# A change to a kernel

A Trainium2 kernel in raw Bass. Each change is traced through the code before it is run; then its result is given, and at the end why.

## The inputs

From the reference program:

~~~python
D_MODEL = 1024
BATCH = 1
SEQ = 512
DEPTH = 1
DEC_BATCH = 8
DEC_SEQ = 1
PAST_LEN = 4096
PAGE_SIZE = 128
D_MIX = D_MODEL
C_CONV = D_MIX // 2
C_SSM = D_MIX - C_CONV
CONV_WIDTH = 31
SSM_GROUP = 16
SSM_GROUPS = C_SSM // SSM_GROUP
SSM_STATE = 64
PEER_HEADS = 8
N_KEYS = 128
N_EXPERTS = N_KEYS * N_KEYS
PEER_TOPK = 16
D_KEY = 128
PEER_BLOCK = 128
EPS = 1e-6
DT_MIN = 1e-3
DT_MAX = 1e-1
kernel_name = "hybrid_conv_s5_peer_adaln_step"
~~~

The reference program's inputs, by name, type and shape:

~~~text
x_prompt: float32 [1, 512, 1024]
x_sample: float32 [8, 1, 1024]
state_conv: float32 [1, 8, 30, 512]
state_ssm_re: float32 [1, 8, 32, 64]
state_ssm_im: float32 [1, 8, 32, 64]
c_prompt: float32 [1, 1024]
c_sample: float32 [8, 1024]
norm1_g: float32 [1, 1024]
norm2_g: float32 [1, 1024]
w_ada: float32 [1, 1024, 6144]
b_ada: float32 [1, 6144]
w_in: float32 [1, 1024, 1536]
conv_w: float32 [1, 31, 512]
conv_b: float32 [1, 512]
conv_ln_g: float32 [1, 512]
conv_ln_b: float32 [1, 512]
ssm_lambda_re: float32 [1, 32, 64]
ssm_lambda_im: float32 [1, 32, 64]
ssm_log_dt: float32 [1, 32]
ssm_b_re: float32 [1, 32, 64, 16]
ssm_b_im: float32 [1, 32, 64, 16]
ssm_c_re: float32 [1, 32, 16, 64]
ssm_c_im: float32 [1, 32, 16, 64]
ssm_d: float32 [1, 512]
ssm_w_glu: float32 [1, 512, 512]
w_out: float32 [1, 1024, 1024]
peer_w_q: float32 [1, 1024, 1024]
peer_keys: float32 [1, 8, 2, 128, 64]
peer_u: float32 [1, 16384, 1024]
peer_v: float32 [1, 16384, 1024]
final_norm_g: float32 [1024]
w_ada_final: float32 [1024, 2048]
b_ada_final: float32 [2048]
~~~

## The kernel

This version passes the check below. Parts that the changes do not touch are left out, as marked.

~~~python
from contextlib import ExitStack
import concourse.bass as bass
from concourse import mybir
F32 = mybir.dt.float32
F32R = mybir.dt.float32r
U32 = mybir.dt.uint32
I32 = mybir.dt.int32
ALU = mybir.AluOpType
ACT = mybir.ActivationFunctionType
AX = mybir.AxisListType
P = 128
D = 1024
KD = D // P
TP, TS = 512, 8
T = TP + TS
L = 8
NC = TP // L
HALVES = ((0, TP // 2), (TP // 2, T))
CC = 512
CT = CC // P
CW = 31
SG, SQ, SN = 32, 16, 64
ST = SG * SN // P
# ... lines 24 to 27 left out
TILES = ((0, 128), (128, 256), (256, 384), (384, 452), (452, 520))
NTT = len(TILES)
EPS = 1e-6
NRAW = 4
RAW = 1024
# ... lines 33 to 70 left out
def ada(pair, first, last):
    return [("ada", PAIR * pair + KD * c + q) for q in range(first, last) for c in range(2)]
# ... lines 73 to 82 stand in the diff
FSP = {_kind: [STREAM[_n][0] for _n in SPLIT].index(_kind) for _kind in ("in", "out", "q")}
assert NSP % 2 == 0
assert NPRE % NRAW == 0
FIRST = {}
for _n, (_kind, _f) in enumerate(STREAM):
    FIRST.setdefault(_kind, _n)
def after(eng, sem, value):
    if isinstance(value, int) and value <= 0:
        return
    eng.wait_ge(sem, value)
def build(nc, dr, out):
    with ExitStack() as base:
        def sb(stack, name, shape, dt=F32):
            return stack.enter_context(nc.sbuf_tensor(name, shape, dt))
        def sem(name):
            return base.enter_context(nc.semaphore(name))
# ... lines 99 to 101 left out
        ud = nc.dram_tensor("u_shuffle", [SG, SQ, L, NC], F32, kind="Internal").ap()
# ... lines 103 to 109 left out
        ident = sb(base, "ident", [P, P])
# ... lines 111 to 117 left out
        ps = base.enter_context(nc.psum_tensor("ps", [P, 8, 512], F32))
        with ExitStack() as s5:
            with ExitStack() as lo_:
                h1lo = sb(lo_, "h1_lo", [P, KD, T], F32R)
                mixlo = sb(lo_, "mixin_lo", [P, KD, T], F32R)
            h1 = sb(s5, "h1", [P, KD, T])
            mixin = sb(s5, "mixin", [P, KD, T])
            uT = sb(s5, "uT", [P, CT, T])
            FO = sb(s5, "FO", [P, 2, ST, L, SQ])
            with ExitStack() as sp_:
                hlm = sb(sp_, "hlm", [P, 2, 2, RAW], F32R)
                rhi = sb(sp_, "rows_hi", [P, KD, T], F32R)
            ET = sb(s5, "ET", [P, 2, ST, P])
# ... lines 131 to 133 left out
            U = sb(s5, "U", [P, SG, NC + 2 * TS])
# ... lines 135 to 164 left out
        Ysb = ET[0:NC + TS, :, :, :].rearrange("p a t n -> p (a t n)").rearrange(
            "p (t i m) -> p t i m", t=CT, i=L)
        yT = h1[:, 0:CT, :]
# ... lines 168 to 173 left out
        with ExitStack() as tk:
            hl = sb(tk, "hl", [P, 2, 2, RAW], F32R)
# ... lines 176 to 182 left out
            with ExitStack() as tp:
                h2 = sb(tp, "h2", [P, 2, KD, T], F32R)
# ... lines 185 to 226 left out
        s_gw = sem("glu_weights_loaded")
# ... lines 228 to 240 left out
        s_ade = sem("modulation_rows_copied")
        s_adt = sem("modulations_transposed")
        s_mods = sem("modulations_ready")
        s_win = sem("input_projection_ready")
# ... lines 245 to 259 left out
        s_Ve = sem("chunk_inputs_copied")
# ... lines 261 to 265 left out
        s_z = sem("gelu_y_ready")
# ... lines 267 to 273 left out
        s_cpj = sem("conv_partial_sums_joined")
# ... lines 275 to 277 left out
        s_hcm = sem("conv_rows_ready")
        s_h1s = sem("h1_samples_split_hi")
        s_h1l = sem("h1_split_lo")
        s_rh = sem("rows_split_hi")
# ... lines 282 to 286 left out
        s_q = sem("query_product_ready")
        s_qe = sem("queries_copied")
        s_sc = sem("scores_ready")
        s_scd = sem("scores_half_copied")
# ... lines 291 to 334 left out
        def in_bank(w):
            return 2 * ((w + 2) % 3)
# ... lines 337 to 342 stand in the diff
                eng.wait_ge(s_wlo, 2 * n + halves)
            else:
# ... lines 345 to 365 left out
        def natural(rows):
            return rows.rearrange("p (c i) -> p i c", i=L)
# ... lines 368 to 373 left out
        def _(sp):
            def load(n):
                kind, f = STREAM[n]
                if n >= NRAW:
                    sp.wait_ge(*USED[n - NRAW])
                sp.dma_start(raw[:, n % NRAW, :], dr["w_" + kind][f]).then_inc(s_raw[n % NRAW], 16)
            sp.dma_start(par[:], dr["par"]).then_inc(s_par, 16)
            sp.dma_start(cT[:], dr["cT"]).then_inc(s_c, 16)
            for n in range(NRAW):
                load(n)
            for k in range(KD):
                sp.dma_start(x[:, k, :], dr["x"][:, k]).then_inc(s_xl, 16)
            for name, t in (("bm", bm[:]), ("cm", cm[:]), ("bada", bada[:]), ("ngain", ngain[:])):
                sp.dma_start(t, dr[name]).then_inc(s_small, 16)
            for n in range(NRAW, NPRE):
                if n == FIRST["in"] + NRAW:
                    for name, t in (("cw", cw[:]), ("cvec", cvec[:]), ("h0", h0[:])):
# ... lines 391 to 400 stand in the diff
                    sp.dma_start(keys[:], dr["keys"]).then_inc(s_keys, 16)
            for m in range(NRAW):
                sp.wait_ge(*USED[NPRE - NRAW + m])
                sp.dma_start(raw[:, m, :], dr["u"][m]).then_inc(s_raw[m], 16)
            def peer_tile(n):
                sp.dma_start(raw[:, n % NRAW, :], dr["u"][n] if n < NK else dr["v"][n - NK])\
                    .then_inc(s_raw[n % NRAW], 16)
            def v_rows(n):
                b, q = divmod(n, KD)
                dst = vrd.rearrange("(i n) d -> i n d", n=NK)[:, b * JB:(b + 1) * JB, q * P:(q + 1) * P]
                sp.dma_start(dst, dr["v"][n].rearrange("p (j d) -> p j d", d=P)).then_inc(s_vrow, 16)
            def load_gates(b):
                sp.dma_start(GBP[b % 2][:, :, :, :].rearrange("p k j t -> p (k j t)"),
                             gpd[b].rearrange("p k n -> p (k n)")).then_inc(s_gl[b % 2], 16)
            def load_act(j):
                sp.dma_start(hring[:, j % 4, :], hd[j][:, 0:ND]).then_inc(s_hl[j % 4], 16)
            stored = 0
            for m in range(NK):
                sp.wait_ge(s_wlo, 2 * (m + 1))
                peer_tile(m + NRAW)
                sp.wait_ge(s_act, NTT + m + 1)
                sp.dma_start(hd[m], actr[:, m % HR, :]).then_inc(s_hst[m % HR], 16)
                for n in range(9 * m // 8, min(9 * (m + 1) // 8, NK)):
                    v_rows(n)
                while GBLK * (stored + 1) <= tokens_before(m):
                    sp.wait_ge(s_gev, SELC + GPB * (stored + 1))
                    sp.dma_start(gpd[:, :, stored, :].rearrange("b p n -> p b n"),
# ... lines 428 to 430 left out
                if m == PRE:
                    for i in range(HR):
                        sp.wait_ge(s_hst[i], 16 * (m // HR))
                    for i in range(2):
                        sp.wait_ge(s_gst[i], 16 * ((NGS + 1 - i) // 2))
# ... lines 436 to 441 left out
                for j in H_AT.get(m - PRE, ()):
                    sp.wait_ge(s_w, j - 3)
                    load_act(j)
            for i in range(HR):
                sp.wait_ge(s_hst[i], 16 * NK // HR)
            for mm in range(NK):
                n = NK + mm
                if n + NRAW < 2 * NK:
                    lows_ready(sp, n, 2)
                    peer_tile(n + NRAW)
                if mm + 12 < NK:
                    sp.wait_ge(s_w, mm + JB + 1)
                    load_act(mm + 12)
                b = mm // JB
                if mm == 0:
                    sp.wait_ge(s_w, JB)
                    load_gates(2)
                if mm % JB == JB - 1 and b + 3 < NB:
                    sp.wait_ge(s_w, JB * (b + 2))
                    load_gates(b + 3)
            sp.wait_ge(s_hs, 3 * (KD + 1))
            for k in range(KD):
                sp.wait_ge(s_h, 2 * KD + k + 1)
                sp.dma_start(out["y"][:, k], yo[:, k, :]).then_inc(s_out, 16)
            sp.wait_ge(s_out, 16 * KD)
        @block.gpsimd
        def _(pool):
# ... lines 469 to 475 left out
            pool.memset(ident[:], 0.0)
            pool.memset(XR[:, :, L:2 * L - 1, :], 0.0)
            pool.memset(XI[:, :, L:2 * L - 1, :], 0.0)
            pool.memset(Cbd[:], 0.0)
            pool.memset(U[:, :, NC:NC + 2 * TS], 0.0)
# ... lines 481 to 483 left out
            pool.affine_select(out=ident[:], in_=ident[:], compare_op=ALU.not_equal, fill=1.0,
                               base=0, pattern=[[-1, P]], channel_multiplier=1).then_inc(s_const, 1)
            def split_lo(k, ring):
                pool.wait_ge(s_hi, k + 1)
                pool.tensor_tensor(ring[:, k % 2, 1, :], raw[:, SPLIT[k] % NRAW, :], ring[:, k % 2, 0, :].bitcast(F32),
                                   ALU.subtract).then_inc(s_lo, 1)
            def load_chunk_rows(i):
                if i < L:
                    dst, src = U[i * SQ:(i + 1) * SQ, :, 0:NC], ud[:, :, i, :]
                elif i == L:
                    dst, src = U[0:SQ, :, NC:NC + TS], usd
                else:
                    dst, src = U[P - SQ:P, :, NC + TS:NC + 2 * TS], usd
                pool.dma_start(dst, src.rearrange("g q c -> q g c")).then_inc(s_ul, 16)
            for t in range(CT):
                pool.wait_ge(s_uev, t + 1)
                pool.dma_start(ud.rearrange("(t g) q i c -> t (g q) (i c)", t=CT)[t], uT[:, t, 0:TP]).then_inc(s_ush, 16)
                pool.dma_start(usd.rearrange("(t g) q s -> t (g q) s", t=CT)[t], uT[:, t, TP:T]).then_inc(s_ush, 16)
            pool.wait_ge(s_ush, 16 * 2 * CT)
            pool.wait_ge(s_const, 1)
            for i in range(L + 2):
                load_chunk_rows(i)
            pool.wait_ge(s_hc, CT)
# ... lines 507 to 512 stand in the diff
            for k in range(2, KD):
                split_lo(FSP["out"] + k, hlm)
            def low_half(n, half):
                c = slice(512 * half, 512 * half + 512)
                pool.wait_ge(s_whi, 2 * n + half + 1)
                pool.tensor_tensor(hl[:, n % 2, 1, c], raw[:, n % NRAW, c], hl[:, n % 2, 0, c].bitcast(F32),
                                   ALU.subtract).then_inc(s_wlo, 1)
            def gather_acts(g):
                after(pool, s_wd, g - GA + 1)
# ... lines 522 to 526 left out
            def gather_v(g, c):
                tok = g * NGT + c
                if c == 0:
                    after(pool, s_vd, g - VG + 1)
# ... lines 531 to 533 left out
            for k in range(FSP["q"], NSP):
                split_lo(k, hl)
# ... lines 536 to 555 left out
        def _(act):
# ... lines 557 to 561 left out
            def modulation_rows(pair):
                act.wait_ge(s_mod, PAIR * (pair + 1))
                after(act, s_adt, pair)
                act.activation(adaR[:], ps[:, 6, :], ACT.Copy).then_inc(s_ade, 1)
            def split_hi(k, ring):
                n_ = SPLIT[k] if k < NSP else NPRE + k - NSP
                act.wait_ge(s_raw[n_ % NRAW], 16 * (n_ // NRAW + 1))
                act.activation(ring[:, k % 2, 0, :], raw[:, n_ % NRAW, :], ACT.Copy).then_inc(s_hi, 1)
# ... lines 570 to 581 left out
                                   bias=mods[:, first + k, 0:1]).then_inc(s_h, 1)
            act.wait_ge(s_xl, 16 * KD)
# ... lines 584 to 598 stand in the diff
                split_hi(FSP["in"] + t + 2, hlm)
                for h, (a, b) in enumerate(HALVES):
                    last = act.activation(uT[:, t, a:b], ps[:, in_bank(t) + h, 0:b - a], ACT.Copy)
                last.then_inc(s_uev, 1)
            for t in range(CT):
                for w in (CT + 2 * t, CT + 2 * t + 1):
                    act.wait_ge(s_win, w + 1)
                    if w + 2 < 3 * CT:
                        split_hi(FSP["in"] + w + 2, hlm)
                after(act, s_hc, t)
                for h, (a, b) in enumerate(HALVES):
                    last = act.activation(sq[:, 0, a:b], ps[:, in_bank(CT + 2 * t + 1) + h, 0:b - a], ACT.Sigmoid)
                last.then_inc(s_sig, 1)
            for e in range(20):
                if e == 12:
                    act.wait_ge(s_V, 1)
                    for a in range(2):
                        for b in range(3):
                            t0, t1 = 6 * b, min(6 * b + 6, ST)
                            act.activation(V[:, a, t0:t1, :].rearrange("p t c -> p (t c)"),
                                           ps[:, 3 * a + b, 0:(t1 - t0) * (NC + 2 * TS)], ACT.Copy).then_inc(s_Ve, 1)
                    act.wait_ge(s_cp, 1)
                    for i in range(4):
                        act.activation(csum[:, i, :], ps[:, i, :], ACT.Copy).then_inc(s_cpe, 1)
# ... lines 623 to 632 left out
                act.activation(dst, src, ACT.Copy).then_inc(s_prepe, 1)
            act.wait_ge(s_cpj, 1)
            act.activation(cv[:, CP, 0:TP], ps[:, 7, :], ACT.Identity, bias=cvec[:, 0, CP:CP + 1]).then_inc(s_cve, 1)
            modulation_rows(1)
            def chunk_outputs(e):
# ... lines 638 to 665 stand in the diff
            squares("conv", cv, CT)
            root("conv")
            for t in range(CT):
# ... lines 669 to 674 stand in the diff
                    split_hi(FSP["out"] + k + 2, hlm)
                act.wait_ge(s_x1, k + 1)
# ... lines 677 to 679 left out
                if k == 3:
                    modulation_rows(2)
                if k in (5, 6):
                    split_hi(FSP["q"] + k - 5, hl)
            root("rms2")
            act.wait_ge(s_hs, KD + 1 + 1)
            act.activation(h2[:, 0, :, TP:T], h2f[:, :, TP:T], ACT.Copy).then_inc(s_h2s, 1)
            for k in range(KD):
                act.wait_ge(s_hs, KD + 1 + k + 2)
                act.activation(h2[:, 0, k, 0:TP], h2f[:, k, 0:TP], ACT.Identity,
                               bias=mods[:, SH2 + k, 0:1]).then_inc(s_h, 1)
            def peer_hi(n, half):
# ... lines 692 to 696 left out
                act.activation(hl[:, n % 2, 0, c], raw[:, n % NRAW, c], ACT.Copy).then_inc(s_whi, 1)
            for k in range(KD):
                if k == KD - 1:
                    modulation_rows(3)
                act.wait_ge(s_q, k + 1)
                if k + 2 < KD:
                    split_hi(FSP["q"] + k + 2, hl)
                for h, (a, b) in enumerate(HALVES):
                    last = act.activation(qT[:, k, a:b], ps[:, 2 * (k % 2) + h, 0:b - a], ACT.Copy)
                last.then_inc(s_qe, 1)
# ... lines 707 to 709 left out
            for t in range(NTT):
                act.wait_ge(s_sc, t + 1)
                for q in range(2):
                    part, h4 = divmod(q, 2)
                    last = act.activation(sc[0:size(t), t, 8 * h4 + part:8 * h4 + 8:2, :],
                                          ps[0:size(t), 4 * (1 - t % 2) + q, :].rearrange("p (a n) -> p a n", n=NK), ACT.Copy)
# ... lines 716 to 721 left out
            def activation(m):
                act.wait_ge(s_ph, 2 * (m + 1))
                after(act, s_hst[m % HR], 16 * (m // HR))
                for h, (a, b) in enumerate(HALVES):
                    last = act.activation(actr[:, m % HR, a:b], ps[:, 2 * (m % 2) + h, 0:b - a], ACT.Gelu_apprx_tanh)
                last.then_inc(s_act, 1)
# ... lines 728 to 731 left out
            def gate_copy(g):
# ... lines 733 to 736 left out
                act.activation(stage[:, step % 2, :, 4 * i:4 * i + 4].rearrange("p j t -> p t j"),
                               ps[:, 4 + g % 2, :].rearrange("p (t j) -> p t j", t=4), ACT.Copy).then_inc(s_gev, 1)
            def weighted_hi(j):
# ... lines 740 to 742 left out
                act.activation(WHL[j // JB % 2][:, 0, j % JB, :], wf[:, j % 2, :], ACT.Copy).then_inc(s_wh, 1)
            copied = 0
            for m in range(NK):
# ... lines 746 to 756 left out
                if m == GATE0 - 1:
                    act.wait_ge(s_selp, 1)
                    for kind in range(3):
                        act.activation(selT[:, kind, 0:ND], ps[:, 4 + kind, 0:ND], ACT.Copy).then_inc(s_gev, 1)
                if m == GCH - 3:
                    exponents(TPD, NTT, 2)
                if m == GCH - 1:
                    act.wait_ge(s_selp, 2)
                    act.activation(selT[:, :, ND:T], ps[:, 4:7, 0:NG], ACT.Copy).then_inc(s_gev, 1)
                for j in W_AT.get(m - PRE, ()):
                    weighted_hi(j)
            for mm in range(NK):
# ... lines 769 to 773 left out
                if mm in SET_END:
# ... lines 775 to 777 left out
                    act.activation(gout[:], ps[:, b:b + 2, :].rearrange("p a n -> p (a n)"), ACT.Copy).then_inc(s_go, 1)
# ... lines 779 to 784 left out
        def _(dve):
# ... lines 786 to 871 left out
            def split_lo(k):
                dve.wait_ge(s_hi, k + 1)
                dve.tensor_tensor(hlm[:, k % 2, 1, :], raw[:, SPLIT[k] % NRAW, :], hlm[:, k % 2, 0, :].bitcast(F32),
                                  ALU.subtract).then_inc(s_lo, 1)
            pw, bb = powers(PR, 1), over(Bb)
            dve.wait_ge(s_const, 1)
            dve.tensor_tensor(XR[:, :, 0:L, :], pw[0], bb[0], ALU.mult)
            tt(xt, pw[1], bb[1], ALU.mult)
            tt(XR[:, :, 0:L, :], XR[:, :, 0:L, :], xt, ALU.subtract)
            def modulations(pair):
                dve.wait_ge(s_adt, pair + 1)
                cols = ps[:, 7, :].rearrange("p (j g s) -> p g j s", j=4, g=4)[:, :, :, 0:1 + TS]
                f0 = PAIR * pair
                dve.tensor_tensor(mods[:, f0:f0 + PAIR, :].rearrange("p (g j) s -> p g j s", g=4), cols,
                                  bada[:, f0:f0 + PAIR].rearrange("p (g j o) -> p g j o", g=4, o=1).broadcast_to(
                                      [P, 4, 4, 1 + TS]), ALU.add).then_inc(s_mods, 1)
                dve.wait_ge(s_mods, pair + 1)
# ... lines 889 to 912 left out
            for g2 in range(2):
                rows = slice(64 * g2, 64 * g2 + 64)
                dve.tensor_copy(Cbd[rows, 0, :, g2, :], cm[rows, 0])
                dve.tensor_scalar(Cbd[rows, 1, :, g2, :], cm[rows, 1], -1.0, None, ALU.mult).then_inc(s_Xr, 1)
            mask = k(39)
            link(dve.tensor_reduce(mask, ident[:].rearrange("p (i q) -> p q i", q=SQ), AX.X, ALU.add))
# ... lines 919 to 922 left out
            modulations(0)
            gain(0, SC1)
            def h1_low(q):
                dve.wait_ge(s_h, q + 1)
# ... lines 927 to 935 stand in the diff
            dve.tensor_tensor(h1lo[:, :, TP:T], h1[:, :, TP:T], rhi[:, :, TP:T].bitcast(F32), ALU.subtract)\
                .then_inc(s_h1l, 1)
            for q in range(KD):
                h1_low(q)
            dve.tensor_tensor(XI[:, :, 0:L, :], pw[0], bb[1], ALU.mult)
            split_lo(FSP["in"] + 2)
            tt(xt, pw[1], bb[0], ALU.mult)
            dve.tensor_tensor(XI[:, :, 0:L, :], XI[:, :, 0:L, :], xt, ALU.add).then_inc(s_Xr, 1)
            split_lo(FSP["in"] + 3)
            dve.wait_ge(s_Xr, 3)
            for c in range(4):
                ts = slice(4 * c, 4 * c + 4)
                cmul([FO[:, 0, ts], FO[:, 1, ts]], powers(PW, 1, ts), over(cm, ts), xt[:, ts])
                split_lo(FSP["in"] + 4 + c)
            dve.tensor_scalar(FO[:, 1], FO[:, 1], -1.0, None, ALU.mult).then_inc(s_Fr, 1)
            link(dve.memset(hc[:, :, 0:CW - 1], 0.0))
            def conv_rows(t):
                dve.wait_ge(s_win, CT + 2 * t + 2)
# ... lines 954 to 964 left out
            def conv_taps(count, tiles):
                for _ in range(count):
                    left = [u for u in tiles if taps[u] < CW and u != CP]
                    if not left:
                        return
                    pair = (left[0], left[len(left) - 1])
                    t = pair[1] if pair[0] == latest[0] else pair[0]
                    latest[0] = t
                    w = taps[t]
                    if w == 0:
                        dve.wait_ge(s_hc, t + 1)
                        ins = dve.tensor_scalar(cv[:, t, 0:TP], hc[:, t, 0:TP], cw[:, t, 0:1], cvec[:, 0, t:t + 1],
                                                ALU.mult, ALU.add)
                    else:
                        dve.wait_ge(s_cv, tapped_at[t])
                        ins = dve.scalar_tensor_tensor(cv[:, t, 0:TP], hc[:, t, w:w + TP], cw[:, t, w:w + 1], cv[:, t, 0:TP],
                                                       ALU.mult, ALU.add)
                    ins.then_inc(s_cv, 1)
                    taps[t] += 1
                    tapped_at[t] = sum(taps)
                    tiles_tapped[t] = sum(taps)
            dve.wait_ge(s_late, 16 * NLATE)
            conv_rows(0)
            conv_taps(4, (0,))
            split_lo(FSP["in"] + 8)
            conv_taps(6, (0,))
            split_lo(FSP["in"] + 9)
            conv_rows(1)
            conv_taps(4, (0, 1))
            split_lo(FSP["in"] + 10)
            conv_taps(6, (0, 1))
            split_lo(FSP["in"] + 11)
            dve.wait_ge(s_ush, 16 * 2 * CT)
            link(dve.tensor_reduce(idq, ident[:].rearrange("p (b j) -> p j b", j=CQ), AX.X, ALU.add))
# ... lines 999 to 1002 left out
            conv_taps(10, (0, 1))
# ... lines 1004 to 1008 left out
            for n4 in range(CT):
                lag0 = Kt[:, n4, (L - 1) * SQ:L * SQ]
# ... lines 1011 to 1028 left out
            dve.wait_ge(s_Ve, 6)
            vr, vi = V[:, 0, :, 0:NC], V[:, 1, :, 0:NC]
# ... lines 1031 to 1036 left out
            link(dve.tensor_copy(wt[:], per_state(MAG8, NC)))
            link(dve.memset(wt[:, :, 0:1], 0.0))
# ... lines 1039 to 1045 stand in the diff
            tt(ssp[:, 0, :], V[:, 0, :, NC - 1], wt[:, :, NC - 1], ALU.subtract)
            dve.tensor_tensor(V[:, 1, :, 0:NC], W2[:, 0], R[:, 1], ALU.mult)
            tt(wt[:], W2[:, 1], R[:, 0], ALU.mult)
            tt(S[:, 1, :, 1:NC], V[:, 1, :, 0:NC - 1], wt[:, :, 0:NC - 1], ALU.add)
            dve.tensor_tensor(ssp[:, 1, :], V[:, 1, :, NC - 1], wt[:, :, NC - 1], ALU.add)
            dve.tensor_copy(S[:, :, :, NC:NC + TS], h0[:]).then_inc(s_S, 1)
            def rows_lo(c, done):
# ... lines 1053 to 1066 stand in the diff
            dve.wait_ge(s_stat, STAT["mean"])
            for h, (a, b) in enumerate(HALVES):
                mean = ps[:, 4 + h, 0:b - a].rearrange("p (o n) -> p o n", o=1).broadcast_to([P, CT, b - a])
                last = dve.scalar_tensor_tensor(cv[:, :, a:b], mean, -1.0 / CC, cv[:, :, a:b], ALU.mult, ALU.add)
            last.then_inc(s_cvd, 1)
# ... lines 1072 to 1088 stand in the diff
            def residual(f, first_gate, done):
                q, gate, bank = x[:, f, :], mods[:, first_gate + f, :], 2 * (f % 2)
# ... lines 1091 to 1100 left out
            modulations(2)
# ... lines 1102 to 1104 left out
            def h2_low(q):
                dve.wait_ge(s_h, KD + q + 1)
                dve.scalar_tensor_tensor(h2[:, 1, q, 0:TP], h2f[:, q, 0:TP], mods[:, SH2 + q, 0:1],
                                         h2[:, 0, q, 0:TP].bitcast(F32), ALU.add, ALU.subtract).then_inc(s_h2l, 1)
            apply_norm("rms2", h2f, SH2)
            dve.wait_ge(s_h2s, 1)
            dve.tensor_tensor(h2[:, 1, :, TP:T], h2f[:, :, TP:T], h2[:, 0, :, TP:T].bitcast(F32), ALU.subtract)\
# ... lines 1112 to 1114 left out
            modulations(3)
            gain(2, SCF)
            dve.wait_ge(s_h2l, KD + 1)
            def scores_half(t):
# ... lines 1119 to 1123 left out
                last.then_inc(s_scd, 1)
            for t in range(NTT):
                scores_half(t)
            dve.wait_ge(s_act, NTT)
            dve.wait_ge(s_scd, NTT)
# ... lines 1129 to 1253 left out
            def gathered_out(s):
# ... lines 1255 to 1258 left out
                for k in range(KD):
# ... lines 1260 to 1264 left out
                    done = dve.scalar_tensor_tensor(q, rows[:, 0:pj, :], mods[:, G2 + k, 0:1], q, ALU.mult, ALU.add)
                if last is not None:
                    link(done)
                    done = dve.tensor_tensor(x[:, :, TP:T], x[:, :, TP:T], smalls[:], ALU.add)
                done.then_inc(s_gox, 1)
                dve.wait_ge(s_gox, s + 1)
            def low_half(n, half):
                c = slice(512 * half, 512 * half + 512)
                dve.wait_ge(s_whi, 2 * n + half + 1)
                dve.tensor_tensor(hl[:, n % 2, 1, c], raw[:, n % NRAW, c], hl[:, n % 2, 0, c].bitcast(F32),
# ... lines 1275 to 1299 left out
        def _(pe):
            def tile(n_):
                pe.wait_ge(s_raw[n_ % NRAW], 16 * (n_ // NRAW + 1))
# ... lines 1303 to 1309 stand in the diff
                        for h in range(2):
                            g = 32 * (2 * c + h)
                            last = pe.matmul(ps[g:g + 32, 6, :], sil[:, q, :], raw[:, n_ % NRAW, h * 512:(h + 1) * 512],
                                             start=q == 0, stop=q == KD - 1)
# ... lines 1314 to 1319 stand in the diff
            PASSES = ((0, 0), (0, 1), (1, 0))
            def sum_squares(norm, q):
# ... lines 1322 to 1325 left out
            def split_dense(kind, ring, rows, taken, sem_, then=lambda t: None):
                for t in range(3 * CT if kind == "in" else KD):
                    k = FSP[kind] + t
                    pe.wait_ge(s_lo, k + 1)
                    if kind == "in":
                        if 3 <= t < 7:
                            pe.wait_ge(s_uev, t - 2)
                        elif t >= 7:
                            pe.wait_ge(s_hc, (t - 5) // 2)
                    elif t >= 2:
                        pe.wait_ge(taken, t - 1)
                    if kind == "out" and t >= 3:
                        sum_squares("rms2", t - 3)
                    bank = in_bank(t) if kind == "in" else 2 * (t % 2)
                    def products(tile, bank, first, last_, passes, ready=None):
                        for i in range(first, last_):
                            q = K_ORDER[kind][i]
                            if kind == "out" and tile == 0 and (i == 0 or i >= CT):
                                pe.wait_ge(s_rl, max(1, i - CT + 2))
                            if ready is not None:
                                pe.wait_ge(ready[0], ready[1] + i)
                            for w, r in passes:
                                for h, (a, b) in enumerate(HALVES):
                                    last = pe.matmul(ps[:, bank + h, 0:b - a],
                                                     ring[:, (FSP[kind] + tile) % 2, w, q * P:(q + 1) * P],
                                                     rows[r][:, q, a:b], start=i == 0 and (w, r) == (0, 0),
                                                     stop=i == KD - 1 and (w, r) == (0, 1))
                        return last
                    if kind == "out" and t == 0:
                        products(0, 0, 0, CT, ORDER)
                        pe.wait_ge(s_lo, k + 2)
                        products(1, 2, 0, CT, ORDER)
                    if kind != "out" and t == 0:
                        pe.wait_ge(s_h1s if kind == "in" else s_h2s, 1)
                        products(0, bank, 0, KD, HIGH, (s_h, 1 if kind == "in" else KD + 1))
                        pe.wait_ge(s_lo, k + 2)
                        products(1, in_bank(1) if kind == "in" else 2, 0, KD, HIGH)
                    if kind != "out" and t < 2:
                        last = products(t, bank, 0, KD, LOW, None if t else (s_h1l if kind == "in" else s_h2l, 2))
                    else:
                        early = kind == "out" and t < 2
                        last = products(t, bank, CT if early else 0, KD, ORDER)
                    last.then_inc(sem_, 1)
                    then(t)
# ... lines 1370 to 1383 left out
            pe.wait_ge(s_sil, 1)
            modulation_rows(0, 0, 2)
# ... lines 1386 to 1399 stand in the diff
                pe.wait_ge(s_ul, 16 * (L + 2))
                for t in range(ST):
                    for g in range(2):
                        for a in range(2):
                            c = (t % 6) * (NC + 2 * TS)
                            last = pe.matmul(ps[64 * g:64 * g + 64, 3 * a + t // 6, c:c + NC + 2 * TS],
                                             ET[:, a, t, 64 * g:64 * g + 64], U[:, 2 * t + g, :], start=True, stop=True)
                last.then_inc(s_V, 1)
            def conv_partial_sums():
# ... lines 1409 to 1414 stand in the diff
                        rows = slice(CQ * r, CQ * r + CQ)
                        last = pe.matmul(ps[o:o + CQ, i, :], tapd[rows, w, :], hc[rows, CP, w:w + TP],
                                         start=w < 4, stop=w + 4 >= CW)
                last.then_inc(s_cp, 1)
# ... lines 1419 to 1427 stand in the diff
                if e < 4:
                    for j in range(4):
# ... lines 1430 to 1433 left out
                elif e < 12:
                    for j in range(4):
                        last = pe.transpose(ps[:, bank, j * P:(j + 1) * P],
                                            X[(e - 4) // 4][:, 4 * (e % 4) + j, 0:L, :].rearrange("p m q -> p (m q)"), ident[:])
                else:
                    n4, ih = divmod(e - 12, 2)
                    pe.wait_ge(s_dg, n4 + 1)
                    for j in range(4):
# ... lines 1442 to 1449 stand in the diff
                    g = CQ * ((c + i) % 4)
                    last = pe.matmul(ps[CQ * c:CQ * c + CQ, 7, :], ident[:, g:g + CQ], csum[:, i, :],
# ... lines 1452 to 1471 stand in the diff
                pe.wait_ge(s_Ye, 2 * t + 2)
# ... lines 1473 to 1481 stand in the diff
                        last = pe.matmul(chunk_out(t, g), S[rows, a, t], FO[rows, a, t].rearrange("p i q -> p (i q)"),
                                         start=False, stop=t % 4 == 3 and a == 1)
                if t % 4 == 3:
                    last.then_inc(s_Y, 1)
# ... lines 1486 to 1508 stand in the diff
                    modulation_columns(2)
# ... lines 1510 to 1516 stand in the diff
            pe.wait_ge(s_mods, 4)
            for t in range(NTT):
                if t >= 2:
                    pe.wait_ge(s_act, t - 1)
                    pe.wait_ge(s_scd, t - 1)
# ... lines 1522 to 1526 left out
                                         qT[rows, h, a:b], keys[rows, h, :], start=True, stop=True)
                last.then_inc(s_sc, 1)
# ... lines 1529 to 1534 stand in the diff
                        last = pe.transpose(ps[:, 4 + kind, a:b], selv[0:b - a, t, kind, :], ident[0:b - a, 0:b - a])
                last.then_inc(s_selp, 1)
            def chosen_g():
                pe.wait_ge(s_top, 2)
                pe.wait_ge(s_gev, SELC + GPB * NGS)
                for kind in range(3):
                    for t in range(TPD, NTT):
                        a, b = TILES[t]
                        last = pe.transpose(ps[:, 4 + kind, a - ND:b - ND], selv[0:b - a, t, kind, :],
                                            ident[0:b - a, 0:b - a])
# ... lines 1545 to 1561 left out
            def first_product(m):
                pe.wait_ge(s_act, NTT + m - 1)
                for q in range(KD):
                    if q % 4 == 0:
                        pe.wait_ge(s_wlo, 2 * m + q // 4 + 1)
                    for w, r in PASSES:
                        for h, (a, b) in enumerate(HALVES):
                            last = pe.matmul(ps[:, 2 * (m % 2) + h, 0:b - a], hl[:, m % 2, w, q * P:(q + 1) * P],
                                             h2[:, r, q, a:b], start=q == 0 and (w, r) == (0, 0),
                                             stop=q == KD - 1 and (w, r) == (1, 0))
                    if q % 4 == 3:
# ... lines 1573 to 1579 stand in the diff
                    chosen_d()
                if m == GCH - 1:
                    chosen_g()
            pe.wait_ge(s_act, NTT + NK)
            for mm in range(NK):
# ... lines 1585 to 1587 left out
                after(pe, s_x1, KD + mm - 1 if mm >= 2 else 0)
                if b == NB - 1 and q >= 3:
                    sum_squares("final", q - 3)
                for j in range(KD):
                    if j % 4 == 0:
                        lows_ready(pe, NK + mm, j // 4 + 1)
                    for w, r in PASSES:
                        last = pe.matmul(ps[:, mm % 2, 0:ND], hl[:, mm % 2, w, j * P:(j + 1) * P], WHL[b % 2][:, r, j, :],
# ... lines 1596 to 1600 left out
                if mm in SET_END:
                    pe.wait_ge(s_go, SET_END[mm] + 1)
                    for k in range(KD):
                        last = pe.transpose(ps[:, 2 + k // 4, (k % 4) * P:(k % 4 + 1) * P], gout[:, k * P:(k + 1) * P], ident[:])
# ... lines 1605 to 1607 left out
_OUTS = {"y": (P, KD, T), "conv_p": (P, CT, CW - 1), "conv_s": (P, CT, TS, CW - 1),
         "ssm_p": (P, 2, ST), "ssm_s": (P, 2, ST, TS)}
def layout(i):
    import numpy as np
    def cols(prompt, sample):
        chunked = prompt.reshape(NC, L, D).transpose(1, 0, 2).reshape(TP, D)
# ... lines 1614 to 1622 left out
    def states(v):
        return v.reshape(ST, P, -1).transpose(1, 0, 2)
# ... lines 1625 to 1639 left out
        "w_glu": tiles(i["ssm_w_glu"][0]),
# ... lines 1641 to 1647 left out
def kernel(**inputs):
# ... lines 1649 to 1654 left out
    dr = {n: nc.dram_tensor(f"in_{n}", a.shape, F32, kind="ExternalInput").ap() for n, a in arrays.items()}
# ... lines 1656 to 1666 left out
~~~

## The check

Each version is built for the chip and then run in the instruction-level simulator with its race detector on. The run must end, and the outputs must be finite and agree with the reference within bounds. A version can fail by a data race, a semaphore race, a deadlock, NaN or inf, wrong values, a read of memory that it has not written, or a refusal by the build. The simulator fills memory that was never written with NaN and refuses most reads of bytes that still belong to an earlier tile.

## Change 1, to the kernel above

~~~diff
--- before.py
+++ after.py
@@ -73,10 +73,10 @@
 def tiles_of(kind, *indices):
     return [(kind, f) for f in indices]
 STREAM = (ada(0, 0, KD) + tiles_of("in", 8, 9, 10, 11, 0, 4, 1, 5, 2, 6, 3, 7)
-          + ada(1, 0, KD) + tiles_of("out", 0, 1)
-          + ada(2, 0, KD) + tiles_of("out", 2, 3, 4, 5, 6, 7)
-          + tiles_of("q", 0, 1) + ada(3, 0, 2)
-          + [tile for f in range(2, KD) for tile in tiles_of("q", f) + ada(3, f, f + 1)])
+          + ada(1, 0, KD) + ada(2, 0, KD) + tiles_of("out", 0, 1, 2, 3, 4, 5, 6, 7)
+          + tiles_of("q", 0, 1) + ada(3, 0, 3)
+          + [tile for f in range(2, KD - 1) for tile in tiles_of("q", f) + ada(3, f + 1, f + 2)]
+          + tiles_of("q", KD - 1))
 NPRE = len(STREAM)
 SPLIT = [_n for _n, (_kind, _) in enumerate(STREAM) if _kind in ("in", "out", "q")]
 NSP = len(SPLIT)
@@ -337,6 +337,8 @@
         H_AT = {3: (4, 5), 4: (6, 7), 5: (8, 9), 6: (10, 11)}
         W_AT = {3: (0, 1), 4: (2, 3), 5: (4, 5), 6: (6, 7)}
         tiles_tapped = [0] * CT
+        CHUNK_BANKS = ((0, 3), (1, 4), (2, 5), (0, 3))
+        GLU_BANKS = ((1, 2), (0, 3))
         SELC = 3
         def lows_ready(eng, n, halves):
             if n < NK + 2:
@@ -391,10 +393,6 @@
                         sp.dma_start(t, dr[name]).then_inc(s_late, 16)
                     for c in range(CT):
                         sp.dma_start(stc[:, c, :, 0:CW - 1], dr["stc"][:, c]).then_inc(s_late, 16)
-                if n == FIRST["out"]:
-                    sp.wait_ge(s_cpj, 1)
-                    for w in range(CT):
-                        sp.dma_start(h1[:, CT + w, 0:CC], dr["w_glu"][w]).then_inc(s_gw, 16)
                 load(n)
                 if n == FIRST["q"] + 1:
                     sp.wait_ge(s_Y, CT)
@@ -507,6 +505,9 @@
             pool.dma_start(out["conv_p"], hc[:, :, TP:TP + CW - 1]).then_inc(s_os, 16)
             for c in range(CT):
                 pool.dma_start(out["conv_s"][:, c], stc[:, c, :, 1:CW]).then_inc(s_os, 16)
+            pool.wait_ge(s_cpj, 1)
+            for w in range(CT):
+                pool.dma_start(h1[:, CT + w, 0:CC], dr["w_glu"][w]).then_inc(s_gw, 16)
             pool.wait_ge(s_S, 2)
             pool.dma_start(out["ssm_p"], ssp[:]).then_inc(s_os, 16)
             pool.dma_start(out["ssm_s"], ssn[:]).then_inc(s_os, 16)
@@ -584,15 +585,14 @@
             squares("rms1", x, KD)
             root("rms1")
             modulation_rows(0)
+            split_hi(FSP["in"], hlm)
             act.wait_ge(s_hs, 1)
             act.activation(rhi[:, :, TP:T], h1[:, :, TP:T], ACT.Copy).then_inc(s_h1s, 1)
             for k in range(KD):
                 act.wait_ge(s_hs, k + 2)
                 act.activation(rhi[:, k, 0:TP], h1[:, k, 0:TP], ACT.Identity,
                                bias=mods[:, SH1 + k, 0:1]).then_inc(s_h, 1)
-                if k == 0:
-                    split_hi(FSP["in"], hlm)
-                if k == 4:
+                if k == 6:
                     split_hi(FSP["in"] + 1, hlm)
             for t in range(CT):
                 act.wait_ge(s_win, t + 1)
@@ -638,28 +638,28 @@
                 b, g2 = divmod(e, 2)
                 act.wait_ge(s_Y, b + 1)
                 act.activation(Ysb[:, b].rearrange("p i (g h q) -> p g h i q", h=2, q=SQ)[:, :, g2],
-                               ps[0:NC + TS, 4 * g2 + b, :].rearrange("p (g i q) -> p g i q", g=4, i=L),
+                               ps[0:NC + TS, CHUNK_BANKS[b][g2], :].rearrange("p (g i q) -> p g i q", g=4, i=L),
                                ACT.Copy).then_inc(s_Ye, 1)
             def gelu_y(t):
                 act.wait_ge(s_yt, t + 1)
                 for h in range(2):
                     act.activation(yT[:, t, h * 256:(h + 1) * 256].rearrange("p (i c) -> p i c", i=4),
-                                   ps[:, 4 * h + t, 0:4 * (NC + TS)].rearrange("p (i c) -> p i c", i=4)[:, :, 0:NC],
+                                   ps[:, CHUNK_BANKS[t][h], 0:4 * (NC + TS)].rearrange("p (i c) -> p i c", i=4)[:, :, 0:NC],
                                    ACT.Gelu_apprx_tanh)
-                act.activation(yT[:, t, TP:T], ps[:, t, NC:NC + TS], ACT.Gelu_apprx_tanh).then_inc(s_z, 1)
+                act.activation(yT[:, t, TP:T], ps[:, CHUNK_BANKS[t][0], NC:NC + TS], ACT.Gelu_apprx_tanh).then_inc(s_z, 1)
             for t in range(CT):
                 chunk_outputs(2 * t)
                 chunk_outputs(2 * t + 1)
                 if t:
                     gelu_y(t - 1)
             gelu_y(CT - 1)
-            split_hi(FSP["out"], hlm)
-            split_hi(FSP["out"] + 1, hlm)
             for t in range(CT):
                 act.wait_ge(s_glu, t + 1)
                 for h, (a, b) in enumerate(HALVES):
-                    last = act.activation(uT[:, t, a:b], ps[:, 2 * (t % 2) + h, 0:b - a], ACT.Sigmoid)
+                    last = act.activation(uT[:, t, a:b], ps[:, GLU_BANKS[t % 2][h], 0:b - a], ACT.Sigmoid)
                 last.then_inc(s_gsig, 1)
+            split_hi(FSP["out"], hlm)
+            split_hi(FSP["out"] + 1, hlm)
             act.wait_ge(s_hsm, CT)
             act.activation(rhi[:, CT:KD, :], mixin[:, CT:KD, :], ACT.Copy).then_inc(s_rh, 1)
             act.wait_ge(s_cvd, 1)
@@ -669,6 +669,8 @@
                 act.wait_ge(s_cn, t + 1)
                 act.activation(mixin[:, t, :], mixin[:, t, :], ACT.Silu,
                                scale=cvec[:, 1, t:t + 1], bias=cvec[:, 2, t:t + 1]).then_inc(s_hcm, 1)
+                act.wait_ge(s_hcm, t + 1)
+                act.activation(rhi[:, t, :], mixin[:, t, :], ACT.Copy).then_inc(s_rh, 1)
             for k in range(KD):
                 if k + 2 < KD:
                     act.wait_ge(s_mix, k + 1)
@@ -927,9 +929,9 @@
                 dve.scalar_tensor_tensor(h1lo[:, q, 0:TP], h1[:, q, 0:TP], mods[:, SH1 + q, 0:1],
                                          rhi[:, q, 0:TP].bitcast(F32), ALU.add, ALU.subtract).then_inc(s_h1l, 1)
             def first_splits(q):
-                if q == 1:
+                if q == 0:
                     split_lo(FSP["in"])
-                if q == 6:
+                if q == 7:
                     split_lo(FSP["in"] + 1)
             apply_norm("rms1", h1, SH1, first_splits)
             dve.wait_ge(s_h1s, 1)
@@ -1039,7 +1041,6 @@
             wtf = wt[:, :, :].rearrange("p t c -> p (t c)")
             for a in range(2):
                 link(dve.tensor_tensor_scan(W2f[:, a, :], wtf, W2f[:, a, :], 0.0, ALU.mult, ALU.add))
-            modulations(1)
             dve.tensor_tensor(V[:, 0, :, 0:NC], W2[:, 0], R[:, 0], ALU.mult)
             tt(wt[:], W2[:, 1], R[:, 1], ALU.mult)
             dve.tensor_tensor(S[:, 0, :, 1:NC], V[:, 0, :, 0:NC - 1], wt[:, :, 0:NC - 1], ALU.subtract)
@@ -1053,14 +1054,15 @@
                 dve.wait_ge(s_rh, done)
                 dve.tensor_tensor(mixlo[:, c, :], mixin[:, c, :], rhi[:, c, :].bitcast(F32),
                                   ALU.subtract).then_inc(s_rl, 1)
+            modulations(1)
             conv_taps(AFTER_SCAN, tuple(range(CT)))
-            split_lo(FSP["out"])
-            split_lo(FSP["out"] + 1)
             for t in range(CT):
                 dve.wait_ge(s_gsig, t + 1)
                 dve.tensor_tensor(mixin[:, CT + t, :], yT[:, t, :], uT[:, t, :], ALU.mult).then_inc(s_hsm, 1)
                 conv_taps(5, tuple(range(CT)))
-            conv_taps(5, tuple(range(CT)))
+            conv_taps(3, tuple(range(CT)))
+            split_lo(FSP["out"])
+            split_lo(FSP["out"] + 1)
             rows_lo(slice(CT, KD), 1)
             conv_taps(CT * CW, tuple(range(CT)))
             dve.wait_ge(s_cve, 1)
@@ -1072,17 +1074,13 @@
             dve.wait_ge(s_cvd, 1)
             reciprocals("conv", CC)
             dve.wait_ge(s_rstd, RSTD["conv"])
-            def conv_split(t):
-                dve.wait_ge(s_hcm, t + 1)
-                dve.tensor_copy(rhi[:, t, :], mixin[:, t, :]).then_inc(s_rh, 1)
-                rows_lo(t, t + 2)
             for t in range(CT):
                 dve.tensor_tensor(mixin[:, t, 0:TP].rearrange("p (i c) -> p i c", i=L), natural(cv[:, t, 0:TP]),
                                   natural(rstd[:, 0:TP]), ALU.mult)
                 dve.tensor_tensor(mixin[:, t, TP:T], cv[:, t, TP:T], rstd[:, TP:T], ALU.mult).then_inc(s_cn, 1)
                 if t:
-                    conv_split(t - 1)
-            conv_split(CT - 1)
+                    rows_lo(t - 1, t + 1)
+            rows_lo(CT - 1, CT + 1)
             a1 = [PW[:, a, :, 1:2].broadcast_to([P, ST, TS]) for a in (0, 1)]
             cmul([ssn[:, 0], ssn[:, 1]], a1, [h0[:, 0], h0[:, 1]], wt[:, :, 0:TS])
             dve.tensor_tensor(ssn[:], ssn[:], V[:, :, :, NC + TS:NC + 2 * TS], ALU.add).then_inc(s_S, 1)
@@ -1303,7 +1301,7 @@
             def modulation_rows(pair, first, last_):
                 for q in range(first, last_):
                     if q == 0:
-                        after(pe, s_mods, pair)
+                        after(pe, s_ade, pair)
                     for c in range(2):
                         n_ = STREAM.index(("ada", PAIR * pair + KD * c + q))
                         tile(n_)
@@ -1314,6 +1312,7 @@
                         last.then_inc(s_mod, 1)
             def modulation_columns(pair):
                 pe.wait_ge(s_ade, pair + 1)
+                after(pe, s_mods, pair)
                 for j in range(4):
                     last = pe.transpose(ps[:, 7, j * P:(j + 1) * P], adaR[:, j * P:(j + 1) * P], ident[:])
                 last.then_inc(s_adt, 1)
@@ -1386,14 +1385,18 @@
             pe.wait_ge(s_const, 1)
             for q in range(KD):
                 sum_squares("rms1", q)
-                if q % 4 == 3:
-                    modulation_rows(0, 2 + q // 4, 3 + q // 4)
-            modulation_rows(0, 4, KD)
+                if q % 2 == 1:
+                    modulation_rows(0, 2 + q // 2, 3 + q // 2)
+            modulation_rows(0, 6, KD)
             modulation_columns(0)
-            split_dense("in", hlm, (rhi, h1lo), None, s_win)
+            def second_modulations(t):
+                if t >= 10:
+                    modulation_rows(1, t - 10, t - 9)
+            split_dense("in", hlm, (rhi, h1lo), None, s_win, second_modulations)
             pe.wait_ge(s_Xr, 3)
             pe.wait_ge(s_hc, CT - 1)
             X = (XR, XI)
+            PAIR_AT = {4: 2, 8: 3, 14: 6, 17: 7}
             def chunk_inputs():
                 pe.wait_ge(s_prepe, 12)
                 pe.wait_ge(s_hc, CT)
@@ -1409,6 +1412,8 @@
                 pe.wait_ge(s_tapd, 1)
                 pe.wait_ge(s_hc, CT)
                 for w in range(CW):
+                    if w == 16:
+                        modulation_rows(1, 5, 6)
                     i = w % 4
                     for r in range(4):
                         o = CQ * ((r + i) % 4)
@@ -1419,9 +1424,11 @@
             for e in range(20):
                 if e == 12:
                     chunk_inputs()
-                    modulation_rows(1, 0, 2)
+                    modulation_rows(1, 4, 5)
                     pe.wait_ge(s_Ve, 6)
                     conv_partial_sums()
+                if e in (4, 8, 14, 17):
+                    modulation_rows(1, PAIR_AT[e], PAIR_AT[e] + 1)
                 if e >= 2:
                     pe.wait_ge(s_prepe, e - 1)
                 bank = 4 + e % 2
@@ -1442,8 +1449,6 @@
                         m = L - 1 - (4 * ih + j)
                         last = pe.transpose(ps[:, bank, j * P:(j + 1) * P], Kt[:, n4, m * SQ:m * SQ + P], ident[:])
                 last.then_inc(s_prep, 1)
-                if e == 15:
-                    modulation_rows(1, 2, 3)
             pe.wait_ge(s_cpe, 4)
             for i in range(4):
                 for c in range(4):
@@ -1452,20 +1457,17 @@
                                      start=i == 0, stop=i == 3)
             last.then_inc(s_cpj, 1)
             pe.wait_ge(s_prepe, 20)
-            modulation_rows(1, 3, 5)
             def chunk_out(t, g):
-                return ps[0:NC + TS, 4 * g + t // 4, (t % 4) * P:(t % 4 + 1) * P]
+                return ps[0:NC + TS, CHUNK_BANKS[t // 4][g], (t % 4) * P:(t % 4 + 1) * P]
             def direct_chunks(g, first, last_):
                 for t in range(first, last_):
                     pe.matmul(chunk_out(t, g), U[:, 2 * t + g, 0:NC + TS], Tm[:, 2 * t + g, :], start=t % 4 == 0, stop=False)
-            pe.wait_ge(s_Ve, 6)
-            direct_chunks(0, 0, ST)
-            modulation_rows(1, 5, KD)
-            direct_chunks(1, 0, ST // 2)
+            direct_chunks(0, 0, 3 * ST // 4)
             pe.wait_ge(s_cve, 1)
             modulation_columns(1)
-            pe.wait_ge(s_mods, 2)
-            direct_chunks(1, ST // 2, ST)
+            modulation_rows(2, 0, 2)
+            direct_chunks(1, 0, 3 * ST // 4)
+            modulation_rows(2, 2, 3)
             pe.wait_ge(s_S, 1)
             pe.wait_ge(s_Fr, 1)
             def y_rows(t):
@@ -1473,9 +1475,13 @@
                 for i in range(L):
                     n = NC + TS if i == 0 else NC
                     c = (i % 4) * (NC + TS)
-                    last = pe.transpose(ps[:, 4 * (i // 4) + t, c:c + n], Ysb[0:n, t, i, :], ident[0:n, 0:n])
+                    last = pe.transpose(ps[:, CHUNK_BANKS[t][i // 4], c:c + n], Ysb[0:n, t, i, :], ident[0:n, 0:n])
                 last.then_inc(s_yt, 1)
             for t in range(ST):
+                if t == 3 * ST // 4:
+                    pe.wait_ge(s_z, 1)
+                    direct_chunks(0, t, ST)
+                    direct_chunks(1, t, ST)
                 for a in range(2):
                     for g in range(2):
                         rows = slice(64 * g, 64 * g + 64)
@@ -1486,23 +1492,23 @@
                     if t > 4:
                         y_rows(t // 4 - 1)
             y_rows(CT - 1)
+            modulation_rows(2, 3, 5)
             pe.wait_ge(s_gw, 16 * CT)
-            pe.wait_ge(s_z, 2)
+            pe.wait_ge(s_z, 3)
             for w in range(CT):
                 if w >= 2:
                     pe.wait_ge(s_gsig, w - 1)
                 for q in range(CT):
-                    if w == 0 and q >= 2:
-                        pe.wait_ge(s_z, q + 1)
+                    if w == 0 and q == CT - 1:
+                        pe.wait_ge(s_z, CT)
                     for h, (a, b) in enumerate(HALVES):
-                        last = pe.matmul(ps[:, 2 * (w % 2) + h, 0:b - a], h1[:, CT + w, q * P:(q + 1) * P], yT[:, q, a:b],
+                        last = pe.matmul(ps[:, GLU_BANKS[w % 2][h], 0:b - a], h1[:, CT + w, q * P:(q + 1) * P], yT[:, q, a:b],
                                          start=q == 0, stop=q == CT - 1)
                 last.then_inc(s_glu, 1)
-            modulation_rows(2, 0, KD - 1)
+            modulation_rows(2, 5, KD)
             order = (CP, 0, 1, 2)
             column_sums(lambda q: cv[:, order[q], :], CT,
                         lambda q: (s_cve, 1) if order[q] == CP else (s_cv, tiles_tapped[order[q]]), False)
-            modulation_rows(2, KD - 1, KD)
             column_sums(sq_rows, CT, lambda q: (s_sq, SQ_BEFORE["conv"] + q + 1), True)
             def third_modulations(t):
                 if t == 4:
@@ -1510,7 +1516,9 @@
             split_dense("out", hlm, (rhi, mixlo), s_x1, s_mix, third_modulations)
             for q in range(KD - 3, KD):
                 sum_squares("rms2", q)
-            split_dense("q", hl, (h2[:, 0], h2[:, 1]), s_qe, s_q, lambda t: modulation_rows(3, t + 1 if t else 0, min(t + 2, KD)))
+            modulation_rows(3, 0, 3)
+            split_dense("q", hl, (h2[:, 0], h2[:, 1]), s_qe, s_q,
+                        lambda t: modulation_rows(3, t + 2, t + 3) if 0 < t < KD - 2 else None)
             modulation_columns(3)
             pe.wait_ge(s_keys, 16)
             pe.wait_ge(s_qe, KD)
@@ -1529,6 +1537,7 @@
             def chosen_d():
                 pe.wait_ge(s_top, 1)
                 pe.wait_ge(s_act, NTT)
+                pe.wait_ge(s_scd, NTT)
                 for kind in range(3):
                     for t in range(TPD):
                         a, b = TILES[t]
@@ -1573,7 +1582,7 @@
                         last.then_inc(s_ph, 1)
                     if slot_token(m, q) is not None:
                         token(slot_token(m, q))
-            pe.wait_ge(s_scd, NTT)
+            pe.wait_ge(s_scd, NTT - 1)
             for m in range(NK):
                 first_product(m)
                 if m == GATE0 - 1:
~~~

### Trace

1. Inventory, in diff order.
 - STREAM: ada(2) moves ahead of all "out" tiles; ada(3,0,3) follows q 0,1; ring `raw`, `USED`.
 - CHUNK_BANKS and GLU_BANKS are new PSUM maps.
 - The w_glu loads (h1[:, 4..7], s_gw) move from SP to gpsimd.
 - ACT: split_hi for in 0,1 shifted, chunk/gelu/GLU banks changed, out splits after the GLU, rhi[:, t] copies added (s_rh).
 - DVE: first_splits at 0 and 7, modulations(1) after S, out split_lo later, conv_split removed.
 - PE: s_mods wait moves from rows to columns; rows of pairs 0 to 3 rescheduled; chunk and GLU banks; last quarter of direct chunks delayed.
 - Scores: chosen_d waits s_scd NTT; the product loop waits NTT-1.

2. Stream length: 16+12+16+16+8+2+6+5·3+1 = 92, a multiple of 4, and NSP = 28 is even. Each pair appears whole: ada(3,0,3), then f=2..6 gives rows 3..7. The consumption order on PE must match.
 - Pair 0: rows 0,1; q=1,3,5,7 give 2,3,4,5; then 6,7.
 - Pair 1: t=10,11 give 0,1; e=4, e=8 and e=12 give 2,3,4; w==16 gives 5; e=14 and e=17 give 6,7.
 - Pair 2: 0,1 / 2 / 3,4 / 5,6,7.
 - Pair 3: 0,1,2, then t=1..5 give t+2 = 3..7. All are in stream order.

3. Can the ring deadlock? Row (1,0) needs the slots of in[8], in[9]; PE at t=10 has already required their s_lo. Rows (1,1) need in[10], in[11], required at t=11. Tile out 0 needs ada(2,6,c0): PE issues `modulation_rows(2, 5, KD)` right after the GLU, which needs s_z and s_gsig besides the w_glu loads, and ACT raises both before split_hi(out). For q: A(3,1,c0) needs q0's low half. ACT splits q0,q1 at k=5,6 of the out loop, before PE's q products. Middle trip: row 5 at t=3 needs q3's low, already required for t=3. Last: row 7 at t=5 needs q5's low; q7 needs A(3,6,c1). ACT's modulation_rows(3), before s_q 8, wants s_mod 64, reached at t=5. No cycle.

4. Is bank 6 still exclusive? in_bank gives banks 0..5, chunk inputs 3a+t//6 give 0..5, prep uses 4,5, partial sums 0..3, the join 7, chunk outputs now 0..5. Rows of pair 1 and 2 can stay open in bank 6. Row 0 of a pair waits s_ade for the previous pair, so ACT has read the bank. Open groups in separate banks do not disturb each other, since the Trainium skill's PSUM page limits a clear to one bank.

5. Bank 7 lost the s_mods wait in rows. Does the join overwrite columns of pair 0 unread? PE earlier waited s_h, raised by ACT after s_hs, which DVE raises after modulations(0). Closed. modulation_columns(1) comes after `pe.wait_ge(s_cve, 1)`, so the ACT read of the conv tile is over. Columns 2 and 3 now carry `after(pe, s_mods, pair)` themselves.

6. Chunk banks, first trip: direct_chunks(0,0,12) writes 0,1,2; g=1 writes 3,4,5. Banks 0..3 are free by s_cpe 4, banks 4,5 by s_prepe 20, V's reads by the s_Ve 6 wait at e==12. At t=7, s_Y=2 and y_rows(0) writes banks 0,3 after s_Ye 2. At t=12 banks 0,3 are reused for block 3 after s_z 1. Can s_z 1 arrive? ACT: chunk_outputs 0..3 need s_Y 2, then gelu_y(0) needs s_yt 1, issued at t=7. Yes. The t=12 direct product has start=True and clears the bank's bits, later ones have start=False and overwrite their own columns, then S·FO accumulates. The last y_rows(3) waits s_Ye 8.

7. GLU: w=0 writes banks 1,2 after s_z 3, covering gelu reads of blocks 1 and 2. ACT may still read 0,3 for block 3; w=1 writes 0,3 after s_z 4, waited at w=0,q=3. w=2 and w=3 wait s_gsig 1 and 2. The mean sums in banks 4,5 follow s_z 4. The out products in 0..3 follow s_rl 1, which DVE raises after s_gsig 4.

8. w_glu on gpsimd: s_cpj 1 is kept; one semaphore, four DMAs, full 64 waited. PE's h1lo reads precede s_cpj on PE, and matmuls complete in order per the Trainium skill's TensorE page. Pool's next wait, s_S 2, comes afterwards and s_cpj does not depend on it. USED also implied s_prepe 20 formerly; prep destinations lie in left-out lines.

9. hlm has 16384 bytes, as ET (Ysb) does, at the same place. split_hi(out) comes after gelu_y(3), hence after s_yt 4: the Ysb reads are finished. The earlier split_hi(in) precedes s_hs 1; whether early DVE work uses that region is in left-out lines. rhi[:, t] is written by ACT after s_cn and after `act.wait_ge(s_hcm, t + 1)`, which orders the Silu result. s_rh runs 1, then t+2; rows_lo(t-1, t+1) waits 2,3,4 and rows_lo(3,5) waits 5. mixlo overlays mixin; DVE overwrites only after s_rh. PE's s_rl values are unchanged.

10. first_splits: q=0 needs s_hi 1, which ACT gives before any s_hs wait. q=7 needs s_hi 2 after ACT k=6, i.e. s_hs 8 = samples plus q 0..6, already raised by DVE. No cycle.

11. modulations(1) after S: it waits s_adt 2, and PE reaches columns(1) without S. The removed early wait also ordered S writes behind PE's Kt transposes. Would S share memory with Kt? The allocations are left out; the printed lines show only that e<12 reads of X finished before s_Ve. This remains open rather than shown faulty. Delayed reads of Tm and U at t=12 precede mixin and rhi writes, which need s_gsig.

12. Scores: last t=4 uses banks 4..7, t=3 banks 0..3. first_product(0) writes 0,1 after s_act 4 and s_scd 4, so t=3 is read. chosen_d writes 4..6 after s_act 5 and s_scd 5. Closed.

13. Every rescheduled wait traces to a producer ahead of it. The riskiest new access is the block 3 write into banks 0,3, closed by `pe.wait_ge(s_z, 1)`. The residual risk is a hidden overlay exposed by steps 9 and 11, which would be a data race. The forecast is a pass.

Verdict before the run: it passes the check (chance of passing: 77 in 100).

### Result

The version passed the check. It also gave the right result on a Trainium2 chip.

## Why change 1 passed

A near version deadlocked:

~~~text
DeadlockException: Deadlock detected!
simulate(): machine quiescent with 64 timeline(s) still parked — deadlock:
  core 0 I-11837: parked on SemWait { wait: SyncWait { sync_type: semaphore, id: 148, ant_name: Some("glu_sigmoid_ready"), wait_mode: sem_ge_imm, wait_value: Some(1), wait_reg: None }, receive_overhead_ns: 29 }
  core 0 I-1556: parked on SemWait { wait: SyncWait { sync_type: semaphore, id: 141, ant_name: Some("chunk_states_ready"), wait_mode: sem_ge_imm, wait_value: Some(2), wait_reg: None }, receive_overhead_ns: 8 }
[cut]
~~~

From that version to this one:

~~~diff
--- before.py
+++ after.py
@@ -654,6 +654,4 @@
                     gelu_y(t - 1)
             gelu_y(CT - 1)
-            split_hi(FSP["out"], hlm)
-            split_hi(FSP["out"] + 1, hlm)
             for t in range(CT):
                 act.wait_ge(s_glu, t + 1)
@@ -661,4 +659,6 @@
                     last = act.activation(uT[:, t, a:b], ps[:, GLU_BANKS[t % 2][h], 0:b - a], ACT.Sigmoid)
                 last.then_inc(s_gsig, 1)
+            split_hi(FSP["out"], hlm)
+            split_hi(FSP["out"] + 1, hlm)
             act.wait_ge(s_hsm, CT)
             act.activation(rhi[:, CT:KD, :], mixin[:, CT:KD, :], ACT.Copy).then_inc(s_rh, 1)
@@ -1057,11 +1057,11 @@
             modulations(1)
             conv_taps(AFTER_SCAN, tuple(range(CT)))
-            split_lo(FSP["out"])
-            split_lo(FSP["out"] + 1)
             for t in range(CT):
                 dve.wait_ge(s_gsig, t + 1)
                 dve.tensor_tensor(mixin[:, CT + t, :], yT[:, t, :], uT[:, t, :], ALU.mult).then_inc(s_hsm, 1)
                 conv_taps(5, tuple(range(CT)))
-            conv_taps(5, tuple(range(CT)))
+            conv_taps(3, tuple(range(CT)))
+            split_lo(FSP["out"])
+            split_lo(FSP["out"] + 1)
             rows_lo(slice(CT, KD), 1)
             conv_taps(CT * CW, tuple(range(CT)))
@@ -1468,5 +1468,5 @@
             modulation_rows(2, 0, 2)
             direct_chunks(1, 0, 3 * ST // 4)
-            modulation_rows(2, 2, 4)
+            modulation_rows(2, 2, 3)
             pe.wait_ge(s_S, 1)
             pe.wait_ge(s_Fr, 1)
@@ -1493,4 +1493,5 @@
                         y_rows(t // 4 - 1)
             y_rows(CT - 1)
+            modulation_rows(2, 3, 5)
             pe.wait_ge(s_gw, 16 * CT)
             pe.wait_ge(s_z, 3)
@@ -1505,5 +1506,5 @@
                                          start=q == 0, stop=q == CT - 1)
                 last.then_inc(s_glu, 1)
-            modulation_rows(2, 4, KD)
+            modulation_rows(2, 5, KD)
             order = (CP, 0, 1, 2)
             column_sums(lambda q: cv[:, order[q], :], CT,
~~~

The place most easily broken is the `raw` ring around the GLU. The new STREAM puts all 16 `ada(2, ...)` tiles before `("out", 0)`. That tile is number 60, and its slot needs `USED[56]`, which is row 6 of pair 2. PE consumes row 6 in `modulation_rows(2, 5, KD)`, after the GLU, and the GLU at w=2 runs `pe.wait_ge(s_gsig, w - 1)`.

The version holds because ACT issues `split_hi(FSP["out"], hlm)` after the sigmoid loop. `s_gsig` therefore never depends on tile 60.

In the near version that split stood before the loop. ACT waited for tile 60, SP for row 4, PE for `s_gsig` 1, and ACT had not yet reached the sigmoids. The message shows a wait for `glu_sigmoid_ready` value 1. The engine is not named, but it is likely PE, since DVE would be held earlier at `split_lo(FSP["out"])`. The wait for `chunk_states_ready` 2 is likely Pool, downstream of the stalled DVE.

Row 6 follows the GLU in both versions, so the moved modulation rows do not by themselves break this cycle. In the kernel before the change, `out` 0 directly followed `ada(1, ...)`, whose rows ended before the GLU, so the early split was safe.

The deciding rule comes from the code: in-order engine queues with a ring slot reused only after `USED`.

The trace in hindsight. The forecast was right. Step 3 decided it: it names `ada(2,6,c0)` as the tile that `out` 0 needs, places its consumer after the GLU, and notes that ACT raises `s_gsig` before `split_hi(out)`. 

Steps 8, 9 and 11 rested partly on left-out allocations or code: where the prep destinations lie, what early DVE work uses the `hlm` region, and whether S shares memory with Kt. The simulator pass with its race detector settles those doubts for the check. For the chip, the evidence is one correct result, which does not prove that no overlap exists.

To carry over. When a shared load ring is reordered, take each engine's first wait on a moved tile, find the tile whose release frees its slot, and check that the releasing instruction does not sit behind a semaphore which the waiting engine raises later.
